# A change to a kernel

A Trainium2 kernel in Tile. Each change is traced through the code before it is run; then its result is given, and at the end why.

## The inputs

From the reference program:

~~~python
D_MODEL = 1024
BATCH = 1
SEQ = 256
DEPTH = 2
NSA_HEADS = 8
NSA_KV_HEADS = 2
NSA_GROUP = NSA_HEADS // NSA_KV_HEADS
NSA_HEAD_DIM = 64
CMP_BLOCK = 32
CMP_STRIDE = 16
CMP_HIDDEN = 128
SLC_BLOCK = 64
N_SELECTED = 16
WINDOW = 512
Q_BLOCK = 128
GDN_HEADS = 4
GDN_HEAD_DIM = 128
GDN_CHUNK = 64
CONV_WIDTH = 4
D_FF = 2816
PLE_DIM = 256
ROPE_THETA = 10000.0
EPS = 1e-6
FORCE_SCORE = 1e6
NEG_INF = -1e30
NSA_WIDTH = NSA_HEADS * NSA_HEAD_DIM
NSA_KV_WIDTH = NSA_KV_HEADS * NSA_HEAD_DIM
GDN_WIDTH = GDN_HEADS * GDN_HEAD_DIM
D_MIX = NSA_WIDTH + GDN_WIDTH
IN_SIZES = (NSA_WIDTH, NSA_KV_WIDTH, NSA_KV_WIDTH, NSA_KV_WIDTH, NSA_KV_WIDTH,
            NSA_KV_WIDTH, NSA_KV_WIDTH, 3 * NSA_HEADS, 3 * GDN_WIDTH, GDN_WIDTH,
            GDN_HEADS, GDN_HEADS)
D_IN = sum(IN_SIZES)
kernel_name = 'hybrid_nsa_gdn_macaron_ple'
~~~

The reference program's inputs, by name, type and shape:

~~~text
x: float32 [1, 256, 1024]
p: float32 [2, 1, 256, 256]
ffn1_norm: float32 [2, 1024]
ffn1_w1: float32 [2, 1024, 2816]
ffn1_w3: float32 [2, 1024, 2816]
ffn1_w2: float32 [2, 2816, 1024]
mix_norm: float32 [2, 1024]
w_in: float32 [2, 1024, 3360]
cmp_pe_k: float32 [2, 32, 64]
cmp_pe_v: float32 [2, 32, 64]
cmp_k_w1: float32 [2, 2048, 128]
cmp_k_w2: float32 [2, 128, 64]
cmp_v_w1: float32 [2, 2048, 128]
cmp_v_w2: float32 [2, 128, 64]
gdn_conv: float32 [2, 4, 1536]
gdn_a_log: float32 [2, 4]
gdn_dt_bias: float32 [2, 4]
gdn_norm: float32 [2, 128]
w_out: float32 [2, 1024, 1024]
ffn2_norm: float32 [2, 1024]
ffn2_w1: float32 [2, 1024, 2816]
ffn2_w3: float32 [2, 1024, 2816]
ffn2_w2: float32 [2, 2816, 1024]
ple_norm: float32 [2, 1024]
ple_gate: float32 [2, 1024, 1024]
ple_proj: float32 [2, 256, 1024]
final_norm: float32 [1024]
~~~

## The kernel

This version passes the check below.

~~~python
import math
from contextlib import ExitStack
import numpy as np
import concourse.bass as bass
import concourse.tile as tile
from concourse import mybir
from concourse._compat import with_exitstack
F32 = mybir.dt.float32
F32R = mybir.dt.float32r
BF = mybir.dt.bfloat16
AF = mybir.ActivationFunctionType
OP = mybir.AluOpType
AX = mybir.AxisListType
PSUM = bass.MemoryType.PSUM
L = 2
D = 1024
S = 256
NT = 2
FF = 2816
NCH = FF // 256
NKD = FF // 128
EPS = 1e-6
NEG = -1e30
NCMP = 15
UNIT = 2048
HALF_UNIT = 1024
C_CUM, C_SUF, C_LEV = 0, 128, 256
C_IDC = C_LEV + 6 * 64
C_INC = C_IDC + 64
C_COS = C_INC + 128
C_SIN = C_COS + 128
C_TRI = C_SIN + 128
C_CM = C_TRI + 128
C_VAL = C_CM + 32
C_KV = C_VAL + 2
C_END = C_KV + 8
S_CONV = 0
S_GN = S_CONV + 48
S_PE = S_GN + 1
S_W2 = S_PE + 32
S_ALOG = S_W2 + 128
S_DT = S_ALOG + 4
S_END = S_DT + 4
def constants():
    c = np.zeros((128, C_END), np.float32)
    a = np.arange(128)
    r, q = a[:, None], a[None, :]
    c[:, C_CUM:C_CUM + 128] = r <= q
    c[:, C_SUF:C_SUF + 128] = r > q
    j, i = a[:, None] % 64, np.arange(64)[None, :]
    for n in range(6):
        b = 1 << n
        c[:, C_LEV + n * 64:C_LEV + (n + 1) * 64] = \
            (j // (2 * b) == i // (2 * b)) & ((i // b) % 2 == 1) & ((j // b) % 2 == 0)
    c[:, C_IDC:C_IDC + 64] = i == j
    c[:, C_INC:C_INC + 128] = np.where(q >= r, 0.0, NEG)
    inv = (np.float32(1.0) / (np.float32(10000.0) ** (np.arange(0, 64, 2, dtype=np.float32) / np.float32(64))))
    ang = np.arange(S, dtype=np.float32)[:, None] * inv.astype(np.float32)[None, :]
    cos = np.cos(np.concatenate([ang, ang], -1)).astype(np.float32)
    sin = np.sin(np.concatenate([-ang, ang], -1)).astype(np.float32)
    c[:, C_COS:C_COS + 128] = cos.reshape(2, 128, 64).transpose(1, 0, 2).reshape(128, 128)
    c[:, C_SIN:C_SIN + 128] = sin.reshape(2, 128, 64).transpose(1, 0, 2).reshape(128, 128)
    c[:, C_TRI:C_TRI + 128] = np.where(q <= r, 0.0, NEG)
    for t in range(NT):
        end = np.arange(16) * 16 + 31 + 1000 * (np.arange(16) == NCMP)
        c[:, C_CM + t * 16:C_CM + (t + 1) * 16] = np.where(end[None, :] <= (a + 128 * t)[:, None], 0.0, NEG)
        c[:, C_VAL + t] = (a + 128 * t) >= 31
    c[:, C_KV:C_KV + 8] = a[:, None] // 16 == np.arange(8)[None, :]
    return c
def w_in_columns():
    q0, kc, vc, ks, vs, kw, vw, gn, qkv, zg, a_in, b_in = np.cumsum(
        [0, 512, 128, 128, 128, 128, 128, 128, 24, 1536, 512, 4]).tolist()
    rng = lambda s, n: np.arange(s, s + n)
    qp = np.concatenate([rng(q0 + 64 * (kv * 4 + i), 64) for i in range(4) for kv in range(2)])
    return np.concatenate([
        rng(a_in, 4), rng(b_in, 4), rng(gn, 24), rng(kc, 128), rng(vc, 128),
        rng(qkv + 512, 512), rng(ks, 128), rng(kw, 128), rng(vs, 128), rng(vw, 128),
        qp, rng(qkv, 512), rng(qkv + 1024, 512), rng(zg, 512)])
def w_out_rows():
    rng = lambda s, n: np.arange(s, s + n)
    return np.concatenate([rng(64 * (kv * 4 + i), 64) for i in range(4) for kv in range(2)] + [rng(512, 512)])
def lay_out(i):
    f = {k: np.asarray(v) for k, v in i.items()}
    o = {}
    o["x"] = f["x"].reshape(NT, 128, D)
    o["pT"] = f["p"].reshape(L, S, 2, 128).transpose(0, 3, 2, 1).reshape(L, 128, 2 * S)
    kt = lambda w: w.reshape(w.shape[0], -1, 128, w.shape[-1])
    for n in (1, 2):
        w13 = np.stack([kt(f[f"ffn{n}_w1"]).reshape(L, 8, 128, NCH, 256),
                        kt(f[f"ffn{n}_w3"]).reshape(L, 8, 128, NCH, 256)], 4)
        w13 = w13.reshape(L, 2, 4, 128, NCH, 512).transpose(0, 4, 1, 3, 2, 5)
        o[f"up{n}"] = w13.reshape(L, NCH * 2, 128, UNIT)
        w2 = kt(f[f"ffn{n}_w2"]).reshape(L, NCH, 2, 128, D).transpose(0, 1, 3, 2, 4)
        o[f"dn{n}"] = w2.reshape(L, NCH, 128, UNIT)
    win = f["w_in"][:, :, w_in_columns()]
    win = win.reshape(L, 2, 4, 128, 3360)
    o["win0"] = win[..., :288].transpose(0, 3, 1, 2, 4).reshape(L, 128, 8 * 288)
    o["win"] = win[..., 288:].reshape(L, 2, 4, 128, 6, 512).transpose(0, 4, 1, 3, 2, 5).reshape(L, 12, 128, UNIT)
    pairs = lambda w: kt(w).reshape(L, -1, 2, 128, D).transpose(0, 1, 3, 2, 4).reshape(L, -1, 128, UNIT)
    o["wout"] = pairs(f["w_out"][:, w_out_rows()])
    o["gate"] = pairs(f["ple_gate"])
    o["proj"] = pairs(f["ple_proj"])
    o["cw1"] = np.stack([f["cmp_k_w1"].reshape(L, 16, 128, 128), f["cmp_v_w1"].reshape(L, 16, 128, 128)], 1) \
        .transpose(0, 1, 3, 2, 4).reshape(L, 2, 128, UNIT)
    gains = np.stack([f[n] for n in ("ffn1_norm", "mix_norm", "ffn2_norm", "ple_norm")], 1)
    gains = gains.reshape(L, 4, 8, 128).transpose(0, 3, 1, 2).reshape(L, 128, 32)
    conv = f["gdn_conv"].reshape(L, 4, 12, 128).transpose(0, 3, 2, 1).reshape(L, 128, 48)
    pe = np.stack([f["cmp_pe_k"], f["cmp_pe_v"]], 1).reshape(L, 2, 16, 128).transpose(0, 3, 1, 2).reshape(L, 128, 32)
    w2 = np.concatenate([f["cmp_k_w2"], f["cmp_v_w2"]], -1)
    row = lambda v: np.broadcast_to(v[:, None, :], (L, 128, 4))
    o["first"] = np.concatenate([np.eye(128, dtype=np.float32), gains[0], gains[1]], -1)
    o["small"] = np.concatenate([conv, f["gdn_norm"][:, :, None], pe, w2,
                                 row(f["gdn_a_log"]), row(f["gdn_dt_bias"])], -1)
    o["fin"] = f["final_norm"].reshape(1, D)
    o["cst"] = constants()
    return {k: np.ascontiguousarray(v, dtype=np.float32) for k, v in o.items()}
class Stream:
    def __init__(self, k, units, ahead):
        self.k, self.units, self.ahead = k, units, ahead
        self.issued, self.taken, self.ready = 0, 0, []
    def issue(self, step=HALF_UNIT):
        ap, cols = self.units[self.issued]
        self.issued += 1
        k, nc = self.k, self.k.nc
        raw = k.tile("raw", [128, UNIT])
        if step == HALF_UNIT:
            nc.sync.dma_start(raw[:, :cols], ap)
        parts = []
        for a in range(0, cols, HALF_UNIT):
            e = min(cols - a, HALF_UNIT)
            if step < HALF_UNIT:
                nc.sync.dma_start(raw[:, a:a + e], ap[:, a:a + e])
            hi, lo = k.tile("hi", [128, HALF_UNIT], F32R), k.tile("lo", [128, HALF_UNIT], F32R)
            for s in range(0, e, step):
                f = min(e, s + step)
                nc.scalar.activation(hi[:, s:f], raw[:, a + s:a + f], AF.Copy)
                nc.vector.tensor_tensor(lo[:, s:f], raw[:, a + s:a + f], hi[:, s:f].bitcast(F32), op=OP.subtract)
            parts.append((hi, lo))
        self.ready.append(lambda c, n: [p[:, c % HALF_UNIT:c % HALF_UNIT + n] for p in parts[c // HALF_UNIT]])
    def next(self):
        while self.issued < len(self.units) and self.issued <= self.taken + self.ahead:
            self.issue()
        self.taken += 1
        return self.ready.pop(0)
class Kern:
    TAGS = dict(raw=(3, 8192), hi=(5, 4096), lo=(5, 4096), xT=(4, 4096), g=(6, 4096), g2=(8, 2048), n=(8, 4096),
                n2=(2, 2048), z=(3, 4096), z0=(1, 2304), m2=(3, 2048), mn=(3, 2048), junk=(1, 1024), ab=(3, 1024))
    pe = 0.0
    ORDER = ("gv", "kv", "q", "gq")
    BANKS = dict(A=2, G=2, N=4)
    def __init__(self, ctx, tc, a, out, stages, dbg=None):
        self.tc, self.nc, self.a, self.out = tc, tc.nc, a, out
        self.dbg = dbg or {}
        pool = lambda name, **kw: ctx.enter_context(tc.tile_pool(name=name, bufs=1, **kw))
        self.cp, self.tp = pool("c"), pool("t")
        self.ps = pool("ps", space=PSUM)
        self.to_come = list(stages)
        self.start(stages)
        for s in stages:
            if s[0] in ("ffn", "mixer", "ple"):
                self.to_come.pop(0)
                getattr(self, s[0])(*s[1:])
    def tile(self, tag, shape, dt=F32, name=None):
        bufs, size = self.TAGS[tag]
        assert int(np.prod(shape[1:])) * (2 if dt == BF else 4) <= size, (tag, shape)
        return self.tp.tile(shape, dt, tag=tag, bufs=bufs, name=name or tag)
    def tiny(self, cols, name, bufs=2):
        return self.tp.tile([128, cols], F32, tag=name, bufs=bufs, name=name)
    def bank(self, tag, shape):
        return self.ps.tile(shape, F32, tag=tag, bufs=self.BANKS[tag], name="b" + tag)
    def start(self, stages):
        nc, a = self.nc, self.a
        self.first = self.cp.tile([128, 128 + 32 * L], F32, name="first")
        nc.sync.dma_start(self.first, a["first"])
        self.ident = self.first[:, :128]
        self.mhalf = self.cp.tile([128, 8], F32, name="mhalf")
        nc.vector.memset(self.mhalf, -0.5)
        nc.scalar.activation(self.tile("junk", [128, 8], F32), self.mhalf, AF.Silu)
        self.x = [self.cp.tile([128, D], F32, name=f"x{t}") for t in range(NT)]
        self.w = Stream(self, self.units(stages), 3)
        for t in range(NT):
            nc.sync.dma_start(self.x[t], a["x"][t])
            for h in range(2):
                self.advance(t, h, False)
            if stages[0][0] == "ffn":
                self.w.issue(512)
        for t in range(NT):
            for h in range(2):
                r = self.rms(t, h)
            self.coming[1].append(r)
        self.c = None
    def constants(self):
        if self.c is not None:
            return
        nc, a = self.nc, self.a
        self.c = self.cp.tile([128, C_END], F32, name="cst")
        nc.sync.dma_start(self.c, a["cst"])
        self.sm = self.cp.tile([128, L, S_END], F32, name="small")
        nc.sync.dma_start(self.sm, a["small"].rearrange("l p c -> p l c"))
        self.ones = self.cp.tile([128, 1], F32, name="ones")
        nc.gpsimd.memset(self.ones, 1.0)
        self.half = self.cp.tile([128, NT, 4], F32, name="half")
        nc.gpsimd.memset(self.half, 0.5)
        self.idb = self.cp.tile([128, 128], BF, name="idb")
        nc.gpsimd.tensor_copy(self.idb, self.ident)
        self.mask = self.cp.tile([128, 128], BF, name="mask")
        nc.gpsimd.tensor_copy(self.mask, self.c[:, C_TRI:C_TRI + 128])
        self.maskc = self.cp.tile([128, NT, 16], BF, name="maskc")
        nc.gpsimd.tensor_copy(self.maskc.rearrange("p t n -> p (t n)"), self.c[:, C_CM:C_CM + 32])
    def units(self, stages):
        a = self.a
        units = []
        for s in stages:
            if s[0] == "ffn":
                _, l, n = s
                units += [(a[f"up{n}"][l, u], UNIT) for u in range(2 * NCH)]
                units += [(a[f"dn{n}"][l, u], UNIT) for u in range(NCH)]
            elif s[0] == "mixer":
                l = s[1]
                units += [(a["win"][l, u], UNIT) for u in range(2)]
                units += [(a["win0"][l][:, u * 288:min(8, u + 3) * 288], min(3, 8 - u) * 288) for u in (0, 3, 6)]
                for name in self.ORDER + ("zg",):
                    c = 2 * ("gk", "kv", "q", "gq", "gv", "zg").index(name)
                    units += [(a["win"][l, u], UNIT) for u in (c, c + 1)]
                units += [(a["wout"][l, u], UNIT) for u in range(4)]
            elif s[0] == "ple":
                l = s[1]
                units += [(a["proj"][l, 0], UNIT)]
                units += [(a["gate"][l, u], UNIT) for u in range(4)]
        return units
    def took(self, out, passes):
        self.pe += max(64, int(np.prod(out.shape[1:]))) * passes / (2400.0 if out.shape[0] > 64 else 4800.0)
    def mm(self, out, lhsT, rhs, start=True, stop=True, part=False):
        self.nc.tensor.matmul(out, lhsT, rhs, start=start, stop=stop, skip_group_check=part)
        self.took(out, 4 if lhsT.dtype == F32 else 1)
    def tr(self, out, x, n=128):
        self.nc.tensor.transpose(out, x, self.ident[:n, :n])
        self.took(out, 2)
    def mm3(self, out, xh, xl, wh, wl, first, last, part=False):
        self.mm(out, xh, wh, first, False, part)
        self.mm(out, xh, wl, False, False, part)
        self.mm(out, xl, wh, False, last, part)
    def rms(self, t, h):
        nc = self.nc
        junk = self.tile("junk", [128, 512], BF)
        if h == 0:
            self.ss = self.tiny(2, f"ss{t}")
        nc.scalar.activation(junk, self.x[t][:, h * 512:(h + 1) * 512], AF.Square, scale=D ** -0.5,
                             accum_out=self.ss[:, h:h + 1])
        if h == 0:
            return
        r = self.tiny(1, f"r{t}")
        nc.gpsimd.tensor_scalar(r, self.ss[:, 0:1], self.ss[:, 1:2], EPS, op0=OP.add, op1=OP.add)
        nc.gpsimd.tensor_tensor(r, r, self.mhalf[:, :1], op=OP.pow)
        return r
    def parts(self, tags, n):
        hi, lo = [[self.tile(tag, [128, 4, S], F32R) for tag in tags] for _ in range(2)]
        return hi, lo, lambda k, t: tuple(p[k // 4][:, k % 4, t * 128:(t + 1) * 128] for p in (hi, lo))
    def advance(self, t, h, rms=True):
        nc = self.nc
        kind, *of = self.to_come[0]
        if kind in ("final", "dump"):
            return getattr(self, kind)(t, h)
        if t == 0 and h == 0:
            n = dict(ffn=2 * (of[-1] - 1), mixer=1, ple=3)[kind]
            self.gain = self.first[:, 128 + 32 * of[0] + 8 * n:136 + 32 * of[0] + 8 * n]
            self.coming = self.parts(["n" if kind == "ple" else "xT"] * 2, 8), []
        (hi, lo, _), rs = self.coming
        cs = slice(t * 128, (t + 1) * 128)
        b = self.bank("G", [128, 4, 128])
        for i in range(4):
            k = h * 4 + i
            self.tr(b[:, i, :], self.x[t][:, k * 128:(k + 1) * 128])
        for i in range(4):
            g = self.gain[:, h * 4 + i:h * 4 + i + 1]
            nc.scalar.activation(hi[h][:, i, cs], b[:, i, :], AF.Copy, scale=g)
            nc.vector.scalar_tensor_tensor(lo[h][:, i, cs], b[:, i, :], g, hi[h][:, i, cs].bitcast(F32),
                                           op0=OP.mult, op1=OP.subtract)
        if rms:
            r = self.rms(t, h)
            if h:
                rs.append(r)
    def arrived(self):
        (_, _, get), rs = self.coming
        return get, rs
    def rows(self, xT, cols, tmajor, bs, kt=4):
        us = [self.w.next() for _ in range(0, 8, kt)]
        bs += [self.bank("A", [128, 512]) for _ in range(NT)]
        order = [(t, k) for t in range(NT) for k in range(8)] if tmajor else \
            [(t, k) for h in range(0, 8, kt) for t in range(NT) for k in range(h, min(8, h + kt))]
        for t, k in order:
            self.mm3(bs[t][:, :cols], *xT(k, t), *us[k // kt]((k % kt) * cols, cols), k == 0, k == 7)
            yield 0.0
    def pairs(self, xT, nu, tail, ready=None):
        bs = {}
        def mm(t, h, k, u):
            if (t, h) not in bs:
                bs[t, h] = self.bank("N", [128, 512])
            self.mm3(bs[t, h], *xT(k, t), *u((k % 2) * D + h * 512, 512), k == 0, k == 2 * nu - 1)
        for i in range(nu - tail):
            u = self.w.next()
            for t in range(NT):
                for k in (2 * i, 2 * i + 1):
                    for h in range(2):
                        mm(t, h, k, u)
                        yield 0.0
        us = [(i, self.w.next()) for i in range(nu - tail, nu)]
        if ready:
            yield from ready()
        for t in range(NT):
            for h in range(2):
                for i, u in us:
                    for k in (2 * i, 2 * i + 1):
                        mm(t, h, k, u)
                yield t, h, bs[t, h]
    def ffn(self, l, n):
        nc = self.nc
        xT, r = self.arrived()
        hh, hl, hT = self.parts("gggnnz", NKD)
        for c in range(NCH):
            if c == 1:
                self.constants()
            bs = []
            for _ in self.rows(xT, 512, True, bs):
                pass
            for t in range(NT):
                s = self.tile("m2", [128, 256])
                nc.scalar.activation(s, bs[t][:, :256], AF.Silu, scale=r[t])
                h = self.tile("m2", [128, 256])
                nc.vector.scalar_tensor_tensor(h, bs[t][:, 256:], r[t], s, op0=OP.mult, op1=OP.mult)
                b = self.bank("G", [128, 2, 128])
                for i in range(2):
                    self.tr(b[:, i, :], h[:, i * 128:(i + 1) * 128])
                k = (2 * c) % 4
                o = (slice(None), slice(k, k + 2), slice(t * 128, (t + 1) * 128))
                nc.scalar.activation(hh[c // 2][o], b, AF.Copy)
                nc.vector.tensor_tensor(hl[c // 2][o], b, hh[c // 2][o].bitcast(F32), op=OP.subtract)
        for t, h, b in filter(bool, self.pairs(hT, NCH, 2)):
            xs = self.x[t][:, h * 512:(h + 1) * 512]
            nc.vector.scalar_tensor_tensor(xs, b, 0.5, xs, op0=OP.mult, op1=OP.add)
            self.advance(t, h)
    def ple(self, l):
        nc = self.nc
        praw = self.tile("m2", [128, 2, S])
        nc.scalar.dma_start(praw, self.a["pT"][l].rearrange("p (k t) -> p k t", k=2))
        ph, pl = self.tile("n2", [128, 2, S], F32R), self.tile("n2", [128, 2, S], F32R)
        nc.scalar.activation(ph, praw, AF.Copy)
        nc.vector.tensor_tensor(pl, praw, ph.bitcast(F32), op=OP.subtract)
        pp = [self.tile("n", [128, D]) for _ in range(NT)]
        pT = lambda k, t: (ph[:, k, t * 128:(t + 1) * 128], pl[:, k, t * 128:(t + 1) * 128])
        for t, h, b in filter(bool, self.pairs(pT, 1, 1)):
            nc.scalar.activation(pp[t][:, h * 512:(h + 1) * 512], b, AF.Copy)
        xT, r = self.arrived()
        hr = [self.tiny(1, f"hr{t}") for t in range(NT)]
        for t in range(NT):
            nc.gpsimd.tensor_scalar(hr[t], r[t], 0.5, None, op0=OP.mult)
        for t, h, b in filter(bool, self.pairs(xT, 4, 2)):
            g = self.tile("m2", [128, 512])
            nc.scalar.activation(g, b, AF.Tanh, scale=hr[t])
            cs = slice(h * 512, (h + 1) * 512)
            nc.vector.scalar_tensor_tensor(g, g, 1.0, pp[t][:, cs], op0=OP.add, op1=OP.mult)
            nc.vector.scalar_tensor_tensor(self.x[t][:, cs], g, 0.5, self.x[t][:, cs], op0=OP.mult, op1=OP.add)
            self.advance(t, h)
    def final(self, t, h):
        nc = self.nc
        cs = slice(h * 512, (h + 1) * 512)
        if t == 0 and h == 0:
            self.fin = self.tile("g", [128, D])
            nc.scalar.dma_start(self.fin, self.a["fin"].to_broadcast([128, D]))
        if h == 0:
            self.y = self.tile("g", [128, D])
            nc.gpsimd.tensor_tensor(self.y[:, cs], self.x[t][:, cs], self.fin[:, cs], op=OP.mult)
            return
        ss, r = self.tiny(1, f"ss{t}"), self.tiny(1, f"r{t}")
        nc.scalar.activation(self.tile("g", [128, D], BF), self.x[t], AF.Square, scale=D ** -0.5, accum_out=ss)
        nc.gpsimd.tensor_scalar(ss, ss, EPS, None, op0=OP.add)
        nc.gpsimd.tensor_tensor(r, ss, self.mhalf[:, :1], op=OP.pow)
        nc.scalar.activation(self.y[:, :512], self.y[:, :512], AF.Copy, scale=r)
        nc.scalar.dma_start(self.out[t][:, :512], self.y[:, :512])
        nc.vector.scalar_tensor_tensor(self.y[:, cs], self.x[t][:, cs], r, self.fin[:, cs], op0=OP.mult, op1=OP.mult)
        nc.sync.dma_start(self.out[t][:, cs], self.y[:, cs])
    def dump(self, t, h):
        if h:
            self.nc.sync.dma_start(self.out[t], self.x[t])
    def weave(self, *streams):
        now, live = 0.0, [[g, 0.0] for g in streams]
        while live:
            s = next((s for s in live if s[1] <= now), None)
            if s is None:
                now = min(s[1] for s in live)
                continue
            self.pe = 0.0
            try:
                lag = next(s[0])
            except StopIteration:
                live.remove(s)
                continue
            now += self.pe
            s[1] = now + (0.1 if lag is False else lag * self.LAG)
            assert now < 1000
    LAG = 1.4
    RANK = "tavpqkn"
    def mixer(self, l):
        nc = self.nc
        self.l = l
        self.constants()
        xT, rr = self.arrived()
        z, g = {}, {}
        def chunk(name, silu=False, cols=512, kt=4, tmajor=False):
            bs = []
            yield from self.rows(xT, cols, tmajor, bs, kt)
            o = self.tile("z0", [128, NT, 288]) if cols < 512 else self.tile("z", [128, NT, 512], name=name)
            for t, b in enumerate(bs):
                nc.scalar.activation(o[:, t], b[:, :cols], AF.Copy, scale=rr[t])
                if silu:
                    self.silu2(o[:, t])
            z[name] = o
            yield 0.0
        def dense():
            yield from chunk("c", cols=288, kt=3)
            for name in self.ORDER:
                yield from chunk(name)
            yield from chunk("zg", True)
        def until(d, name, lag=0.0):
            while name not in d:
                yield False
            yield lag
        def gates():
            yield from until(z, "c", 1.0)
            yield from self.gates(g, z["c"])
        def keys():
            yield 1.0
            yield from self.conv(g, "k", z["gk"], 4)
            yield from self.gdn_keys(g)
            yield from until(g, "gc", 1.0)
            yield from self.gdn_decays(g)
            yield from self.gdn_inverse(g)
            yield from until(g, "vb", 1.0)
            yield from until(g, "attn")
            yield from self.gdn_scan(g)
            yield from until(z, "zg", 1.0)
            yield from self.gdn_finish(g, z["zg"])
        def queries():
            yield from until(z, "gq", 1.0)
            yield from self.conv(g, "q", z["gq"], 0)
            yield from until(g, "ke", 1.0)
            yield from self.gdn_queries(g)
        def values():
            yield from until(z, "gv", 1.0)
            yield from self.conv(g, "v", z["gv"], 8)
            yield from until(g, "k2")
            yield from self.gdn_values(g)
        def attention():
            cw1 = []
            for i in range(2):
                for h in range(2):
                    c = self.tile("n", [128, 8, 128], name="cw1")
                    nc.sync.dma_start(c, self.a["cw1"][l, i][:, h * 1024:(h + 1) * 1024]
                                      .rearrange("p (m j) -> p m j", m=8))
                    cw1.append(c)
            yield from until(z, "c", 1.0)
            yield from self.compress(g, z["c"], cw1)
            yield from until(z, "kv", 1.0)
            yield from self.nsa_prepare(g, "nk", lambda t: z["kv"][:, t, :256], 4, "n2")
            yield from until(z, "q", 1.0)
            yield from self.nsa_prepare(g, "nq", lambda t: z["q"][:, t], 8, "n")
            yield from self.nsa(g, z["kv"])
        def project():
            yield from until(g, "nsa", 1.0)
            oT = lambda k, t: g["nsa"](k, t) if k < 4 else g["gdn"](k - 4, t)
            for got in self.pairs(oT, 4, 2, lambda: until(g, "gdn", 1.0)):
                if not isinstance(got, tuple):
                    yield got
                    continue
                t, h, b = got
                xs = self.x[t][:, h * 512:(h + 1) * 512]
                nc.vector.tensor_tensor(xs, b, xs, op=OP.add)
                self.advance(t, h)
                yield 0.0
        for _ in chunk("gk", tmajor=True):
            pass
        streams = dict(k=keys(), t=gates(), q=queries(), v=values(), a=attention(), n=dense(), p=project())
        self.weave(*[streams[c] for c in self.RANK])
    def sigmoid(self, out, x):
        nc = self.nc
        nc.scalar.activation(out, x, AF.Exp, scale=-1.0)
        nc.vector.tensor_scalar(out, out, 1.0, None, op0=OP.add)
        nc.vector.reciprocal(out, out)
    def t8(self, name):
        return self.tp.tile([128, NT, 4], F32, tag=name, bufs=1, name=name)
    def gates(self, o, z0):
        nc, l, t8 = self.nc, self.l, self.t8
        sg = self.tp.tile([128, NT, 28], F32, tag="sg", bufs=1, name="sg")
        x, e, w, p = t8("gx"), t8("ge"), t8("gw"), t8("gp")
        dt = self.sm[:, l, None, S_DT:S_DT + 4].to_broadcast([128, NT, 4])
        nc.vector.tensor_tensor(x, z0[:, :, 0:4], dt, op=OP.add)
        nc.vector.tensor_scalar(w, x, -1.0, None, op0=OP.mult)
        nc.vector.tensor_tensor(w, w, x, op=OP.min)
        nc.scalar.activation(e, w, AF.Exp)
        self.sigmoid(sg, z0[:, :, 4:32])
        nc.vector.tensor_scalar(w, e, 2.0, None, op0=OP.add)
        nc.vector.reciprocal(w, w)
        nc.vector.tensor_tensor(e, e, w, op=OP.mult)
        nc.vector.tensor_tensor(w, e, e, op=OP.mult)
        nc.vector.tensor_scalar(p, w, 1.0 / 17, None, op0=OP.mult)
        for n in range(15, 1, -2):
            nc.vector.scalar_tensor_tensor(p, p, 1.0 / n, w, op0=OP.add, op1=OP.mult)
        nc.vector.scalar_tensor_tensor(p, p, 1.0, e, op0=OP.add, op1=OP.mult)
        nc.vector.tensor_scalar(x, x, 0.0, None, op0=OP.max)
        nc.vector.scalar_tensor_tensor(p, p, 2.0, x, op0=OP.mult, op1=OP.add)
        ea = self.tp.tile([128, 4], F32, tag="ea", bufs=1, name="ea")
        nc.scalar.activation(ea, self.sm[:, l, S_ALOG:S_ALOG + 4], AF.Exp)
        ld = t8("ld")
        nc.vector.scalar_tensor_tensor(ld, p, -1.0, ea[:, None, :].to_broadcast([128, NT, 4]),
                                       op0=OP.mult, op1=OP.mult)
        b = self.bank("G", [128, 2, NT, 4])
        yield 5.0
        self.mm(b[:, 0], self.c[:, C_CUM:C_CUM + 128], ld)
        self.mm(b[:, 1], self.c[:, C_SUF:C_SUF + 128], ld)
        gc = self.tp.tile([128, 2, NT, 4], F32, tag="gc", bufs=1, name="gc")
        nc.vector.tensor_copy(gc, b)
        ge = t8("gce")
        nc.scalar.activation(ge, gc[:, 1], AF.Exp)
        o.update(beta=sg[:, :, 0:4], g=sg[:, :, 4:28], gc=gc[:, 0], ekd=ge[:, 0])
        yield 0.5
    def rope(self, z, t, nh):
        nc = self.nc
        o, u = (self.tile("mn", [128, nh, 64]) for _ in range(2))
        tab = lambda c, n: self.c[:, None, c + 64 * t:c + 64 * t + n].to_broadcast([128, nh, n])
        nc.vector.tensor_tensor(o, z, tab(C_COS, 64), op=OP.mult)
        for h in (0, 32):
            nc.gpsimd.tensor_tensor(u[:, :, h:h + 32], z[:, :, 32 - h:64 - h], tab(C_SIN + h, 32), op=OP.mult)
        nc.vector.tensor_tensor(o, o, u, op=OP.add)
        return o
    def compress(self, g, z0, cw1):
        nc, l = self.nc, self.l
        head = lambda t, c: z0[:, t, c:c + 128].rearrange("p (h d) -> p h d", h=2)
        kc = [self.rope(head(t, 32), t, 2) for t in range(NT)]
        vc = [head(t, 160) for t in range(NT)]
        kcm = [self.tp.tile([128, 2, 16], F32R, tag=f"kcm{i}", bufs=1, name=f"kcm{i}") for i in range(2)]
        vcm = self.tp.tile([128, 8, 64], F32, tag="vcm", bufs=1, name="vcm")
        blks = []
        yield 2.0
        for i, src in enumerate((kc, vc)):
            b = self.bank("N", [128, 2, 128])
            for kv in range(2):
                for t in range(NT):
                    for par in range(2):
                        self.mm(b[par * 64:par * 64 + 64, kv, t * 64:t * 64 + 64], src[t][:, kv, :],
                                self.ident[:, par::2])
            xs = self.tile("mn", [128, 2, 128])
            nc.scalar.activation(xs, b, AF.Copy)
            blk = self.tile("mn", [128, 16, 2, 16])
            nc.gpsimd.memset(blk, 0.0)
            pe = self.sm[:, l, S_PE + 16 * i:S_PE + 16 * i + 16]
            for kv in range(2):
                win = bass.AP(tensor=xs.tensor, offset=xs[:, kv, :].offset,
                              ap=[list(xs.ap[0]), [1, 16], [8, NCMP]])
                nc.vector.tensor_tensor(blk[:, :, kv, :NCMP], win, pe[:, :, None].to_broadcast([128, 16, NCMP]),
                                        op=OP.add)
            blks.append(blk)
            yield 0.0 if i == 0 else 2.0
        hb = self.bank("N", [64, 128])
        for m in range(16):
            for i in range(2):
                self.mm(hb[32 * i:32 * i + 32], blks[i][:, m].rearrange("p k n -> p (k n)"),
                        cw1[i * 2 + m // 8][:, m % 8, :], m == 0, m == 15)
            if m % 4 == 3:
                yield 0.0 if m < 15 else 2.0
        h = self.tile("mn", [64, 128])
        self.sigmoid(h, hb)
        nc.vector.tensor_tensor(h, h, hb, op=OP.mult)
        b = self.bank("N", [128, 2, 2, 16])
        self.tr(b.rearrange("p i k n -> p (i k n)"), h, 64)
        hT = self.tile("mn", [128, 2, 2, 16])
        nc.scalar.activation(hT, b, AF.Copy)
        yield 0.6
        w2 = [self.sm[:, l, S_W2 + 64 * i:S_W2 + 64 * i + 64] for i in range(2)]
        kb = self.bank("N", [128, NCMP])
        vb = self.bank("N", [128, 64])
        for kv in range(2):
            self.mm(kb[kv * 64:kv * 64 + 64], w2[0], hT[:, 0, kv, :NCMP])
        hv = self.tile("mn", [128, 4, 2, 16])
        nc.gpsimd.tensor_copy(hv, hT[:, 1:2].to_broadcast([128, 4, 2, 16]))
        self.mm(vb, hv.rearrange("p r k n -> p (r k n)"), w2[1])
        for p in range(2):
            nc.gpsimd.memset(kcm[p].rearrange("p a n -> p (a n)").bitcast(F32), 0.0)
        for kv, R in enumerate(self.HALF):
            hi, lo = (p[R, kv, :NCMP] for p in kcm)
            nc.vector.tensor_copy(hi, kb[R])
            nc.vector.tensor_tensor(lo, kb[R], hi.bitcast(F32), op=OP.subtract)
        nc.vector.tensor_tensor(vcm, vb[:, None, :].to_broadcast([128, 8, 64]),
                                self.c[:, C_KV:C_KV + 8, None].to_broadcast([128, 8, 64]), op=OP.mult)
        g.update(kcm=kcm, vcm=vcm)
        yield 0.5
    def silu2(self, y):
        u = self.tile("m2", [128, 512])
        self.nc.scalar.activation(u, y, AF.Tanh, scale=0.5)
        self.nc.vector.scalar_tensor_tensor(y, u, 1.0, y, op0=OP.add, op1=OP.mult)
    def conv(self, g, name, z, f0):
        nc, l = self.nc, self.l
        y = self.tile("g", [128, 4, S], name="y")
        for f2 in range(2):
            b = self.bank("G", [128, 2, S])
            for i in range(2):
                for t in range(NT):
                    f = f2 * 2 + i
                    self.tr(b[:, i, t * 128:(t + 1) * 128], z[:, t, f * 128:(f + 1) * 128])
            yield 0.3
            for i in range(2):
                f = f2 * 2 + i
                w = lambda s: self.sm[:, l, S_CONV + (f0 + f) * 4 + 3 - s:S_CONV + (f0 + f) * 4 + 4 - s]
                nc.scalar.activation(y[:, f], b[:, i], AF.Copy, scale=w(0))
                for s in range(1, 4):
                    nc.vector.scalar_tensor_tensor(y[:, f, s:], b[:, i, :S - s], w(s), y[:, f, s:],
                                                   op0=OP.mult, op1=OP.add)
            self.silu2(y[:, f2 * 2:f2 * 2 + 2].rearrange("p f s -> p (f s)"))
        yield 5.0
        g[name + "T"] = y
    HALF = (slice(0, 64), slice(64, 128))
    def products(self, name, g, t):
        b = self.bank("G", [128, 4, 128])
        cs = slice(t * 128, (t + 1) * 128)
        for h in range(4):
            self.mm(b[:, h], g["kT"][:, h, cs], g[name][:, h, cs])
        return b
    def gdn_rows(self, g, name, t):
        b = self.bank("G", [128, 4, 128])
        for h in range(4):
            self.tr(b[:, h], g[name][:, h, t * 128:(t + 1) * 128])
        return b
    def squares(self, ss, src):
        for h in range(4):
            junk = self.tile("junk", [128, 128], BF)
            self.nc.scalar.activation(junk, src[:, h], AF.Square, accum_out=ss[:, h:h + 1])
    def gdn_keys(self, g):
        nc = self.nc
        g["kd"] = self.tile("g2", [128, 4, 128], name="kd")
        k2 = self.t8("k2")
        for t in range(NT):
            b = self.gdn_rows(g, "kT", t)
            yield 0.3
            if t == 0:
                nc.vector.tensor_copy(g["kd"], b)
            self.squares(k2[:, t], b)
        nc.vector.tensor_scalar(k2, k2, 4 * EPS, None, op0=OP.add)
        g["k2"] = k2
        yield 2.5
    def gdn_decays(self, g):
        nc, t8, HALF = self.nc, self.t8, self.HALF
        gc = g["gc"]
        c, kds = t8("c"), self.tiny(4, "kds")
        nc.vector.reciprocal(c, g["k2"])
        nc.vector.tensor_tensor(c, c, g["beta"], op=OP.mult)
        nc.vector.tensor_tensor(kds, c[:, 0], g["ekd"], op=OP.mult)
        eg = self.tile("g2", [128, 4, 128], name="eg")
        dc = self.tile("g", [128, NT, 4, 128], name="dc")
        inc = self.c[:, C_INC:C_INC + 128]
        for t in range(NT):
            b = self.bank("G", [128, 4, 128])
            for h in range(4):
                self.tr(b[:, h, :], gc[:, t, h:h + 1].to_broadcast([128, 128]))
            yield 0.3
            for h in range(4):
                nc.vector.scalar_tensor_tensor(dc[:, t, h], b[:, h], gc[:, t, h:h + 1], inc,
                                               op0=OP.subtract, op1=OP.add)
            if t:
                nc.scalar.activation(eg, b, AF.Exp)
            nc.scalar.activation(dc[:, t], dc[:, t], AF.Exp)
            nc.gpsimd.tensor_tensor(dc[:, t], dc[:, t], c[:, t, :, None].to_broadcast([128, 4, 128]), op=OP.mult)
        yield 3.0
        ad, ao = (self.tile("g2", [128, NT, 4, 64], name=n) for n in ("ad", "ao"))
        for t in range(NT):
            b = self.products("kT", g, t)
            for R, I, d in ((HALF[0], HALF[0], ad), (HALF[1], HALF[1], ad), (HALF[0], HALF[1], ao)):
                nc.vector.tensor_tensor(d[R, t], b[R, :, I], dc[R, t, :, I], op=OP.mult)
            yield 0.5 + 1.5 * t
        nc.gpsimd.tensor_tensor(g["kd"], g["kd"], kds[:, :, None].to_broadcast([128, 4, 128]), op=OP.mult)
        g.update(eg=eg, a=ad, ao=ao, dc=dc)
        self.decayed(g, "kT", "ke")
    def decayed(self, g, name, to):
        g[to] = self.tile("g2", [128, 4, 128], name=to)
        self.nc.gpsimd.tensor_tensor(g[to], g[name][:, :, 128:], g["eg"], op=OP.mult)
    def gdn_inverse(self, g):
        nc, HALF = self.nc, self.HALF
        lev = lambda n: self.c[:, None, C_LEV + n * 64:C_LEV + (n + 1) * 64].to_broadcast([128, 4, 64])
        idc = self.c[:, None, C_IDC:C_IDC + 64].to_broadcast([128, 4, 64])
        T, TT, Y = (self.tile("g2", [128, NT, 4, 64], name=n) for n in ("T", "TT", "Y"))
        flat = lambda x: x.rearrange("p h i -> p (h i)")
        def mm(t, lhs, rhs):
            b = self.bank("G", [128, 4, 64])
            for h in range(4):
                for R in HALF:
                    self.mm(b[R, h], lhs[R, h], rhs[R, h])
            return b
        ab = {}
        def level(n, t):
            ab[n, t] = self.tile("ab", [128, 4, 64])
            nc.gpsimd.tensor_tensor(ab[n, t], g["a"][:, t], lev(n), op=OP.mult)
        for t in range(NT):
            level(0, t)
            nc.vector.tensor_tensor(TT[:, t], idc, ab[0, t], op=OP.subtract)
            nc.vector.transpose(flat(T[:, t]), flat(TT[:, t]))
            level(1, t)
        for n in range(1, 6):
            for t in range(NT):
                nc.scalar.activation(Y[:, t], mm(t, ab[n, t], T[:, t]), AF.Copy)
                if n < 5:
                    level(n + 1, t)
                yield 0.5 * t
            for t in range(NT):
                if n < 5:
                    b = mm(t, TT[:, t], Y[:, t])
                    nc.vector.tensor_tensor(T[:, t], T[:, t], b, op=OP.subtract)
                    nc.vector.transpose(flat(TT[:, t]), flat(T[:, t]))
                else:
                    b = mm(t, Y[:, t], TT[:, t])
                    nc.vector.tensor_tensor(TT[:, t], TT[:, t], b, op=OP.subtract)
                yield 0.9 * t
        g["TT"] = TT
    def gdn_queries(self, g):
        nc = self.nc
        attn = self.tile("g", [128, NT, 4, 128], name="attn")
        for t in range(NT):
            b = self.products("qT", g, t)
            nc.vector.tensor_tensor(attn[:, t], b, g["dc"][:, t], op=OP.mult)
            yield 0.5
        self.decayed(g, "qT", "qe")
        q2, r = self.t8("q2"), self.t8("rqs")
        for t in range(NT):
            b = self.gdn_rows(g, "qT", t)
            yield 0.3
            self.squares(q2[:, t], b)
        nc.gpsimd.tensor_scalar(q2, q2, 4 * EPS, None, op0=OP.add)
        nc.gpsimd.tensor_tensor(r, q2, self.mhalf.rearrange("p (t h) -> p t h", t=NT), op=OP.pow)
        nc.gpsimd.tensor_scalar(r, r, 128.0 ** -0.5, None, op0=OP.mult)
        g.update(attn=attn, rqs=r)
        yield 0.5
    def gdn_values(self, g):
        nc = self.nc
        vb = self.tile("g", [128, NT, 4, 128], name="vb")
        norm = self.t8("kn")
        nc.gpsimd.tensor_tensor(norm, g["k2"], self.half, op=OP.pow)
        nc.gpsimd.tensor_scalar(norm, norm, 0.5, None, op0=OP.mult)
        for t in range(NT):
            b = self.gdn_rows(g, "vT", t)
            yield 0.3
            nc.vector.tensor_tensor(vb[:, t], b, norm[:, t, :, None].to_broadcast([128, 4, 128]), op=OP.mult)
        g["vb"] = vb
        yield 0.5
    def gdn_scan(self, g):
        nc = self.nc
        v, o = g["vb"], self.tile("g", [128, NT, 4, 128], name="o")
        bank = lambda: self.bank("G", [128, 4, 128])
        A, B = self.HALF
        for t in range(NT):
            if t:
                b = bank()
                for h in range(4):
                    self.mm(b[:, h], g["ke"][:, h], st[:, h])
                nc.vector.tensor_tensor(v[:, t], v[:, t], b, op=OP.subtract)
                yield 1.0
            y = self.tile("g2", [128, 4, 128], name="y")
            for R in (A, B):
                if R is B:
                    b = bank()
                    for h in range(4):
                        self.mm(b[B, h], g["ao"][A, t, h], y[A, h])
                    nc.vector.tensor_tensor(v[B, t], v[B, t], b[B], op=OP.subtract)
                    yield 1.0
                b = bank()
                for h in range(4):
                    self.mm(b[R, h], g["TT"][R, t, h], v[R, t, h])
                nc.scalar.activation(y[R], b[R], AF.Copy)
                yield 0.9
            if t == 0:
                b = bank()
                for h in range(4):
                    self.mm(b[:, h], g["kd"][:, h], y[:, h])
                st = self.tile("g2", [128, 4, 128], name="st")
                nc.vector.tensor_copy(st, b)
                yield 0.0
            b = bank()
            for h in range(4):
                if t:
                    self.mm(b[:, h], g["qe"][:, h], st[:, h], True, False)
                self.mm(b[:, h], g["attn"][:, t, h], y[:, h], not t, True)
            nc.scalar.activation(o[:, t], b, AF.Copy)
            yield 0.8
        g["o"] = o
    def gdn_finish(self, g, szg):
        nc, l, os = self.nc, self.l, g["o"]
        oh, ol, get = self.parts("g", 4)
        for t in range(NT):
            o = os[:, t]
            ss, f = self.tiny(4, "oss"), self.tiny(4, "of")
            rqs = g["rqs"][:, t]
            for h in range(4):
                junk = self.tile("junk", [128, 128], BF)
                nc.scalar.activation(junk, o[:, h], AF.Square, scale=rqs[:, h:h + 1], accum_out=ss[:, h:h + 1])
            nc.gpsimd.tensor_scalar(f, ss, 1.0 / 128, EPS, op0=OP.mult, op1=OP.add)
            nc.gpsimd.tensor_tensor(f, f, self.mhalf[:, :4], op=OP.pow)
            nc.vector.scalar_tensor_tensor(f, f, 0.5, rqs, op0=OP.mult, op1=OP.mult)
            og = self.tile("m2", [128, 4, 128])
            for h in range(4):
                nc.vector.scalar_tensor_tensor(og[:, h], o[:, h], f[:, h:h + 1], szg[:, t, h * 128:(h + 1) * 128],
                                               op0=OP.mult, op1=OP.mult)
            b = self.bank("G", [128, 4, 128])
            for h in range(4):
                self.tr(b[:, h], og[:, h])
            yield 0.5
            gn = self.sm[:, l, S_GN:S_GN + 1]
            ts = slice(t * 128, (t + 1) * 128)
            nc.scalar.activation(oh[0][:, :, ts], b, AF.Copy, scale=gn)
            nc.vector.scalar_tensor_tensor(ol[0][:, :, ts], b, gn, oh[0][:, :, ts].bitcast(F32),
                                           op0=OP.mult, op1=OP.subtract)
        g["gdn"] = get
    def nsa_prepare(self, g, name, z, nh, tag):
        nc = self.nc
        nf = nh // 2
        hi, lo = (self.tile(tag, [128, nf, S], F32R) for _ in range(2))
        for t in range(NT):
            src = self.rope(z(t).rearrange("p (h d) -> p h d", h=nh), t, nh)
            yield 2.0
            b = self.bank("N", [128, nf, 128])
            for f in range(nf):
                self.tr(b[:, f], src[:, 2 * f:2 * f + 2].rearrange("p h d -> p (h d)"))
            ts = slice(t * 128, (t + 1) * 128)
            nc.scalar.activation(hi[:, :, ts], b, AF.Copy)
            nc.vector.tensor_tensor(lo[:, :, ts], b, hi[:, :, ts].bitcast(F32), op=OP.subtract)
        g[name] = hi, lo
        yield 1.0
    def nsa(self, g, z4):
        nc, HALF = self.nc, self.HALF
        q, k, kcm, vcm = (g[n] for n in ("nq", "nk", "kcm", "vcm"))
        nh, nl, get = self.parts("n", 4)
        G = lambda t: g["g"][:, t].rearrange("p (h b) -> p h b", b=3)
        cols = lambda t: slice(t * 128, (t + 1) * 128)
        oT, ps = {}, {}
        def scores(out, t, R, i, keys):
            for n, (a, b) in enumerate(((0, 0), (0, 1), (1, 0))):
                self.mm(out, q[a][R, i, cols(t)], keys(b), False, n == 2, True)
        def compressed(t):
            pc = self.tp.tile([128, 4, 2, 16], F32, tag="pc", bufs=2, name="pc")
            cs = self.bank("N", [128, 4, 2, 16])
            self.mm(cs.rearrange("p i k n -> p (i k) n"), self.idb, self.maskc[:, t, None, :].to_broadcast([128, 8, 16]), True, False, True)
            for i in range(4):
                scores(cs[:, i], t, slice(0, 128), i, lambda b: kcm[b])
            m8 = self.tiny(8, "m8").rearrange("p (i k) -> p i k", k=2)
            nc.vector.tensor_reduce(m8, cs, axis=AX.X, op=OP.max)
            nc.vector.tensor_tensor(pc, cs, m8[:, :, :, None].to_broadcast([128, 4, 2, 16]), op=OP.subtract)
            nc.scalar.activation(pc, pc, AF.Exp, scale=0.125)
            s8 = self.tiny(8, "s8").rearrange("p (i k) -> p i k", k=2)
            nc.vector.tensor_reduce(s8, pc[:, :, :, :NCMP], axis=AX.X, op=OP.add)
            nc.vector.reciprocal(s8, s8)
            nc.vector.scalar_tensor_tensor(s8, s8, self.c[:, C_VAL + t:C_VAL + t + 1],
                                           G(t)[:, :, 0].rearrange("p (k i) -> p i k", k=2), op0=OP.mult, op1=OP.mult)
            nc.vector.tensor_tensor(pc, pc, s8[:, :, :, None].to_broadcast([128, 4, 2, 16]), op=OP.mult)
            yield 0.2
            return pc
        def opened(t, pc):
            b = self.bank("N", [128, 128])
            self.tr(b, pc.rearrange("p i k n -> p (i k n)"))
            pT = self.tile("mn", [128, 128], name="pcT")
            nc.scalar.activation(pT, b, AF.Copy)
            yield 0.5
            oT[t] = self.bank("N", [128, 4, 128])
            for i in range(4):
                self.mm(oT[t][:, i], vcm[:, 2 * i:2 * i + 2].rearrange("p k d -> p (k d)"), pT, not i, False, True)
            yield 0.0
        def softmax(t, a):
            nk = t + 1
            nb = 2 // nk
            ps[t, a] = []
            for kv, R in enumerate(HALF):
                p = self.tile("n", [128, 2, 2, nk * 128], name="p")
                ps[t, a].append(p)
                mx, sm = (self.tp.tile([128, 2, 2], F32, tag=n, bufs=4, name=n) for n in ("mx", "smx"))
                for i in range(0, 2, nb):
                    sc = self.bank("N", [128, nb, 2, nk * 128])
                    self.mm(sc[:, :, :, t * 128:t * 128 + 128].rearrange("p j b k -> p (j b) k"), self.idb,
                            self.mask[:, None, :].to_broadcast([128, 2 * nb, 128]), True, False, True)
                    for j in range(nb):
                        scores(sc[:, j], t, R, a * 2 + i + j, lambda b: k[b][R, :, :nk * 128])
                    s = slice(i, i + nb)
                    nc.vector.tensor_reduce(mx[:, s], sc, axis=AX.X, op=OP.max)
                    nc.vector.tensor_scalar(mx[:, s], mx[:, s], -0.125, None, op0=OP.mult)
                    for j in range(nb):
                        for br in range(2):
                            nc.scalar.activation(p[:, i + j, br], sc[:, j, br], AF.Exp, scale=0.125,
                                                 bias=mx[:, i + j, br:br + 1], accum_out=sm[:, i + j, br:br + 1])
                    yield 0.6
                nc.vector.reciprocal(sm, sm)
                nc.vector.tensor_tensor(sm, sm, G(t)[:, kv * 4 + a * 2:kv * 4 + a * 2 + 2, 1:], op=OP.mult)
                for i in range(2):
                    for br in range(2):
                        nc.vector.tensor_scalar(p[:, i, br], p[:, i, br], sm[:, i, br:br + 1], None, op0=OP.mult)
        def values(t, a):
            for br in range(2):
                for kt in range(t + 1):
                    b = self.bank("N", [128, 2, 2, 128])
                    for kv in range(2):
                        for i in range(2):
                            self.tr(b[:, kv, i], ps[t, a][kv][:, i, br, cols(kt)])
                    pT = self.tile("mn", [128, 2, 2, 128], name="pT")
                    nc.scalar.activation(pT, b, AF.Copy)
                    yield 0.7
                    for kv, R in enumerate(HALF):
                        c = 256 + br * 128 + kv * 64
                        self.mm(oT[t][R, a * 2:a * 2 + 2], z4[:, kt, c:c + 64], pT[:, kv], False, (br, kt) == (1, t), True)
                    yield 0.0
        def closed(t):
            nc.scalar.activation(nh[0][:, :, cols(t)], oT[t], AF.Copy)
            nc.vector.tensor_tensor(nl[0][:, :, cols(t)], oT[t], nh[0][:, :, cols(t)].bitcast(F32), op=OP.subtract)
            yield 0.5
        pc = yield from compressed(0)
        yield from softmax(0, 0)
        yield from opened(0, pc)
        yield from softmax(0, 1)
        yield from values(0, 0)
        pc = yield from compressed(1)
        yield from softmax(1, 0)
        yield from values(0, 1)
        yield from closed(0)
        yield from opened(1, pc)
        yield from softmax(1, 1)
        yield from values(1, 0)
        yield from values(1, 1)
        yield from closed(1)
        g["nsa"] = get
@with_exitstack
def body(ctx, tc, a, out, stages, dbg=None):
    Kern(ctx, tc, a, out, stages, dbg)
STAGES = [s for l in range(L) for s in (("ffn", l, 1), ("mixer", l), ("ffn", l, 2), ("ple", l))] + [("final",)]
def kernel(**inputs):
    import concourse.bacc as _bacc
    from concourse.bass_utils import run_bass_kernel_spmd as _run
    arrays = lay_out(inputs)
    nc = _bacc.Bacc("TRN2", target_bir_lowering=False, num_devices=1)
    a = {k: nc.dram_tensor(k, v.shape, F32, kind="ExternalInput").ap() for k, v in arrays.items()}
    out = nc.dram_tensor("out", (NT, 128, D), F32, kind="ExternalOutput").ap()
    with tile.TileContext(nc) as tc:
        body(tc, a, out, STAGES)
    r = _run(nc, [arrays], core_ids=[0])
    return np.asarray(r.results[0]["out"]).reshape(1, S, D)
~~~

## The check

Each version is built for the chip and then run in the instruction-level simulator with its race detector on. The run must end, and the outputs must be finite and agree with the reference within bounds. A version can fail by a data race, a semaphore race, a deadlock, NaN or inf, wrong values, a read of memory that it has not written, or a refusal by the build. The simulator fills memory that was never written with NaN and refuses most reads of bytes that still belong to an earlier tile. Tile gives a tile its slot at its first write; tiles of one tag take their slots in the order in which the code first writes them, while other ready work may be reordered; a deadlock over slots is found when the kernel is built.

## Change 1, to the kernel above

~~~diff
--- before.py
+++ after.py
@@ -146,7 +146,7 @@
     TAGS = dict(raw=(3, 8192), hi=(5, 4096), lo=(5, 4096), xT=(4, 4096), g=(6, 4096), g2=(8, 2048), n=(8, 4096),
                 n2=(2, 2048), z=(3, 4096), z0=(1, 2304), m2=(3, 2048), mn=(3, 2048), junk=(1, 1024), ab=(3, 1024))
     pe = 0.0
-    ORDER = ("gv", "kv", "q", "gq")
+    ORDER = ("kv", "q", "gq", "gv")
     BANKS = dict(A=2, G=2, N=4)
     def __init__(self, ctx, tc, a, out, stages, dbg=None):
         self.tc, self.nc, self.a, self.out = tc, tc.nc, a, out
@@ -399,7 +399,7 @@
             s[1] = now + (0.1 if lag is False else lag * self.LAG)
             assert now < 1000
     LAG = 1.4
-    RANK = "tavpqkn"
+    RANK = "kqvpatn"
     def mixer(self, l):
         nc = self.nc
         self.l = l
~~~

### Trace

1. Hunk 1 changes `ORDER` from gv, kv, q, gq to kv, q, gq, gv. It sets the weight order in `units` and the chunk order in `dense`, and so the first writes of tag z (3 slots). Hunk 2 changes `RANK` from "tavpqkn" to "kqvpatn", so `weave` traces the same seven streams by another priority. That touches the order of tags G, g and m2 and of `self.w.next()`.

2. Do weights still match their chunks? `units` and `dense` both loop over `self.ORDER`. The offset comes from `("gk", "kv", "q", "gq", "gv", "zg").index(name)`: kv gives 2 and 3, q 4 and 5, gq 6 and 7, gv 8 and 9, zg 10 and 11. gk and the three win0 units stay in front. Both sides move together.

3. `RANK` still holds k, q, v, p, a, t, n once each. Does any stream read a name before it exists? `keys` reads `z["gk"]`, made by the chunk run before the weave. `queries` waits for gq, then ke, which is set after eg and dc. `values` waits for gv and k2. `nsa` reads `g["g"]` with no `until`, and gates now rank below attention. Gates become eligible about 1.4 us after c, then yield 5.0*1.4 = 7. Attention must first wait for kv and q, each about 16*3*512/2400 = 10.2 us of PE, and then for both prepares. The gates therefore finish well earlier.

4. `project` also calls `self.w.next()`, without waiting for zg. If nsa ended before zg's first step, it would take zg's weights. After q, attention must sit out 1.4+2.8+2.8+1.4 = 8.4 us for nq. The nsa lags are 0.4+2.4+4.8+1.0+2.8+5.6+1.0 = 18.0, times 1.4 = 25.2. Together that is 33.6 us, plus 1.4 in `project`.

5. In those gaps dense must finish gq and gv, 2*10.2 = 20.5 us, then make one zg step, which takes both zg units. Higher-ranked work competes. Inverse costs 20 products of 8*0.053, about 8.5 us in all. Keys reach it near 29 us at a guess, while q ends later, so perhaps about half is left. Queries add conv 0.85, products 1.7 and rows 0.85, about 3.4. Some 26 us remain against 20.5, and each dense step of 0.64 us may overrun a lag, which gives dense more. zg is taken first by a margin of several microseconds on this estimate.

6. Tag z: gk, kv, q fill three slots. gq needs gk released, which conv k does. gv needs q or gq released: the rope of nq or conv q. zg needs one more, from conv q, conv v or the rope. kv stays live through `values(1, 1)`, so one slot is pinned and two rotate. None of those readers needs a later z tile. The A banks wait only for these z writes.

7. Tag g, 6 slots: kT, dc, qT, attn, vT and vb are six at most before `o`. `o` comes after vb and attn exist, when vT and qT have had their last reads. oh and ol find dc, kT or vb gone after the scan. Reordering among the six cannot exhaust the tag.

8. Tag g2, 8 slots: kd, eg, ad, ao, ke, then TT, T, Y before the first yield of `gdn_inverse`. Queries trace `qe` as a ninth. Does it close a cycle? It needs ad released, whose last reader is `level(5, t)`, or T after n = 5. Those depend on ab, T, TT and Y, not on qe, and no later g2 tile is needed inside the inverse. Ready work passes the waiting qe; the scan's y and st come later.

9. G has two banks, and conv and `gdn_rows` hold one across a yield. q and v can hold both while k asks for a third. The holders' readers need g, m2, junk or small tiles, all available by step 7 or short-lived; none needs k's new bank. Gates' bank is first written after the yield of 5.0, and its reader follows at once.

10. N is used by attention alone until `g["nsa"]` exists, then by `project`. Its `advance` writes new xT tiles only after gdn, hence after zg's last read of the old ones. The hi and lo units follow one order, zg before wout.

11. The riskiest new access is `project`'s `self.w.next()` against zg's, held apart by about 35 us of lag over 20.5 us of dense work; next is `qe` waiting for ad. No failing line was met, so the forecast is a pass, with the modelled timing as the residual doubt.

Verdict before the run: it passes the check (chance of passing: 80 in 100).

### Result

The version passed the check.

## Why change 1 passed

A near version deadlocked:

~~~text
DeadlockException: Deadlock detected!
Tile Y_2211 (needed by I-2233, InstActivation from kernel.py::707) is waiting for a slot of tag 'g2' of pool 't' (bufs=7); all of that tag's slots are held by TT_2210, T_2209, ad_2167, ao_2168, eg_2037, kd_1909, ke_2207.
Tile bG_2258 (needed by I-2259, InstMatmult from kernel.py::237) is waiting for a slot of tag 'G' of pool 'ps' (bufs=2); all of that tag's slots are held by bG_2224, bG_2245.
Tile ab_2342 (needed by I-2343, InstTensorTensor from kernel.py::699) is waiting for a slot of tag 'ab' (without tag= or offset=, a tile's tag is its name) of pool 't' (bufs=3); all of that tag's slots are held by ab_2234, ab_2255, ab_2330.
[cut]
~~~

From that version to this one:

~~~diff
--- before.py
+++ after.py
@@ -144,8 +144,8 @@
         return self.ready.pop(0)
 class Kern:
-    TAGS = dict(raw=(3, 8192), hi=(5, 4096), lo=(5, 4096), xT=(4, 4096), g=(6, 4096), g2=(7, 2048), n=(8, 4096),
+    TAGS = dict(raw=(3, 8192), hi=(5, 4096), lo=(5, 4096), xT=(4, 4096), g=(6, 4096), g2=(8, 2048), n=(8, 4096),
                 n2=(2, 2048), z=(3, 4096), z0=(1, 2304), m2=(3, 2048), mn=(3, 2048), junk=(1, 1024), ab=(3, 1024))
     pe = 0.0
-    ORDER = ("gv", "kv", "q", "gq")
+    ORDER = ("kv", "q", "gq", "gv")
     BANKS = dict(A=2, G=2, N=4)
     def __init__(self, ctx, tc, a, out, stages, dbg=None):
@@ -400,5 +400,5 @@
             assert now < 1000
     LAG = 1.4
-    RANK = "tavpqkn"
+    RANK = "kqvpatn"
     def mixer(self, l):
         nc = self.nc
~~~

The tightest place is tag `g2`. `gdn_keys` and `gdn_decays` leave `kd`, `eg`, `ad`, `ao` and `ke` live. `gdn_inverse` then makes `T`, `TT` and `Y` and writes all three before its first yield, with no yield between `self.decayed(g, "kT", "ke")` and that point. That is eight tiles, whatever `RANK` or `ORDER` says, and `g2=(8, 2048)` gives exactly eight slots.

With `g2=(7, 2048)` the message shows TT, T, ad, ao, eg, kd and ke holding all seven while `Y_2211` waits. `ad` is read until `level(5, t)`, whose place in the `ab` rotation depends on products written to `Y`. `T` and `TT` are needed with `Y`, and `ao`, `kd` and `ke` are needed by the scan, which needs the inverse. `eg` waits for `qe`, itself a later g2 tile. Nothing can free a slot. The waits on `bG_2258` and `ab_2342` are likely consequences.

With eight slots the ninth tile, `qe`, waits only for a release such as `ad`'s, which does not depend on `qe`.

The rule is the stated slot rule: slots go at first write, in code order within a tag. The near version already had the kernel's old `ORDER` and `RANK`, which pass with eight slots, so those two lines do not explain its deadlock. Under the new order, `units` and `dense` still read the same `ORDER`.

On a chip. No chip run of this version is shown, and a pass in the simulator leaves that open.

The trace in hindsight. The forecast was right. Step 8 decided it: it counts kd, eg, ad, ao, ke, T, TT and Y as eight and follows `qe` as the ninth to the release of `ad`. The nsa lags recount to 18.0 and 25.2 us, the wait for nq to 8.4, a chunk to 10.24, the inverse to 8.5 and the queries to 3.4. Step 5 rests partly on guesses: "Keys reach it near 29 us" and "about half is left" are not derived; by the model clock keys reach it near 35.5 us, about when q ends, so nearly all of it is left. The pass settles that the weight units stayed in order here and that tags z, g, g2 and the G banks did not lock. Step 11 ranked the weight order above `qe`, while the near run shows g2 to be the place with no slot to spare.

To carry over. When a change reorders interleaved streams or alters a tag's slot count, count the tiles of that tag first written before the earliest release that does not itself need the next tile. Also check that streams sharing one weight queue still take units in the listed order.
